# A change to a kernel

A Trainium2 kernel in raw Bass. Each change is traced through the code before it is run; then its result is given, and at the end why.

## The inputs

From the reference program:

~~~python
D_MODEL = 2048
BATCH = 1
SEQ = 512
DEPTH = 1
PLE_DIM = 256
D_CONV = D_MODEL // 2
CONV_K = 3
D_REC = D_MODEL // 2
HG_HEAD_DIM = 128
HG_HEADS = D_REC // HG_HEAD_DIM
HG_VDIM = D_REC // HG_HEADS
CHUNK = 64
EPS = 1e-6
LB_FLOOR = 1e-30
IN_SPLITS = [D_CONV, D_CONV, D_CONV, D_CONV,
             D_REC, D_REC, D_REC, D_REC,
             D_MODEL, D_MODEL]
IN_COLS = sum(IN_SPLITS)
ATTN_WIDTH = D_MODEL // 2
HEAD_DIM_ATTN = 128
N_HEADS_ATTN = ATTN_WIDTH // HEAD_DIM_ATTN
DILATION_PATTERNS = ((128, 1), (512, 4), (2048, 16))
RET_WIDTH = D_MODEL // 2
N_HEADS_RET = 4
RET_V_DIM = RET_WIDTH // N_HEADS_RET
RET_QK_DIM = RET_V_DIM // 2
RET_CHUNK = 128
MIX_WIDTH = ATTN_WIDTH + RET_WIDTH
IN_SPLIT_SIZES = (ATTN_WIDTH, ATTN_WIDTH, ATTN_WIDTH, ATTN_WIDTH,
                  N_HEADS_RET * RET_QK_DIM, N_HEADS_RET * RET_QK_DIM, RET_WIDTH, RET_WIDTH)
IN_PROJ_WIDTH = sum(IN_SPLIT_SIZES)
NORM_EPS = 1e-6
MASK_VALUE = -1e30
_drawn_inputs = setup_inputs
def setup_inputs(seed=0):
    out = dict(first_inputs(seed))
    for name, value in second_inputs(seed + 1).items():
        if name != "x":
            out[name + "_2"] = value
    return out
def setup_inputs(seed=0):
    import zlib
    import numpy as np
    out = dict(_drawn_inputs(seed))
    spreads = {}
    factors = {'norm_mix_g': 3.964,
     'hg_norm_g': 8.0,
     'ple_norm_g': 8.0,
     'final_norm_g': 2.703,
     'norm_gain_2': 8.0,
     'b_ada_2': 3.572,
     'final_gain_2': 2.844}
    for name, (base, spread) in spreads.items():
        noise = np.random.default_rng([zlib.crc32(name.encode()), seed]).standard_normal(out[name].shape)
        drawn = base * np.exp(spread * noise) if base else spread * noise
        out[name] = __import__('jax').numpy.asarray(drawn.astype(out[name].dtype))
    for name, factor in factors.items():
        out[name] = (out[name] * factor).astype(out[name].dtype)
    return out
~~~

## The kernel

This version passes the check below. Parts that the changes do not touch are left out, as marked.

~~~python
from collections import deque
import numpy as np
import concourse.bass as bass
from concourse import mybir
F32 = mybir.dt.float32
F32R = mybir.dt.float32r
F16 = mybir.dt.float16
U16 = mybir.dt.uint16
ALU = mybir.AluOpType
ACT = mybir.ActivationFunctionType
S = 512
D = 2048
# ... lines 13 to 18 left out
NRAW, NSPL = 4, 3
# ... lines 20 to 29 left out
class Signal:
    def __init__(self, nc, name, by=1):
        self.sem, self.by, self.n, self.at = nc.alloc_semaphore(name), by, 0, {}
    def step(self, *events):
        self.n += self.by
        for e in events:
            assert e not in self.at, e
            self.at[e] = self.n
        return self.by
class Engine:
    def __init__(self, e):
        self.e, self.met, self.table = e, {}, None
    def wait_ge(self, signal, value):
        if self.met.get(signal, 0) < value:
            self.e.wait_ge(signal.sem, value)
            self.met[signal] = value
# ... lines 46 to 79 left out
def idle(n):
    for _ in range(n):
        yield
class Turns:
    def __init__(self):
        self.chores, self.specials, self.pace, self.owed = deque(), deque(), 1.0, 0.0
# ... lines 86 to 99 left out
    def finish(self, queue):
        while queue:
            yield from self.piece(queue)
# ... lines 103 to 110 left out
def _plan():
    cg, bg, xa, za, q, fl, iv, og = [1024 * i for i in range(8)]
# ... lines 113 to 115 left out
    for half in range(2):
        for name, c in (("fl", fl), ("q", q), ("iv", iv), ("cg", cg), ("xa", xa), ("bg", bg), ("za", za)):
            add((name, half), "w_in", 0, 16, c + 512 * half)
    for half in range(2):
# ... lines 120 to 149 left out
LASTU = range(FIRST["out", 3], len(UNITS))
# ... lines 151 to 159 stand in the diff
    return min(n + AHEAD if n or k else 0, len(UNITS) - 1) + 1
def lo_upto(n, k):
    return hi_upto(n, k) if n < 2 else min(hi_upto(n, k), n + AHEAD + k % 2)
def load_upto(n, k):
    return min(lo_upto(n, k) + NRAW, len(UNITS))
def feed_upto(k, nk, ahead):
    return min((k if k < 2 else k - k % 2 + 1) + 1 + ahead, nk)
def build(nc, xT, pT, vec, logits, cst, masks, ident, w_in, w_a, w_b, w_o, w_gate, w_proj,
# ... lines 168 to 170 left out
    T, A, V, G, Y = (Engine(e) for e in (nc.tensor, nc.scalar, nc.vector, nc.gpsimd, nc.sync))
    base = 16512
    def sb(name, shape, dt, at):
        return nc.alloc_sbuf_tensor_at(name, [128] + shape, dt, offset=base + at)
# ... lines 175 to 177 left out
    XH = sb("XH", [16, 512], F32R, 40960)
    XL = sb("XL", [16, 512], F32R, 73728)
    C0 = 106496
# ... lines 181 to 185 left out
    VV = sb("V", [NVEC], F32, C0 + 3072)
# ... lines 187 to 189 left out
    W0 = C0 + 3680 + 4 * NVEC
# ... lines 191 to 194 left out
    def high_of(m):
# ... lines 196 to 220 stand in the diff
            return [(dense, ("unit", KEPT[0] - 1))]
        return [(dense, ("unit", m - NSPL))] * (m >= NSPL)
    def vcol(name, j):
        a, w = VEC[name]
        assert j < w
        return VV[:, a + j:a + j + 1]
# ... lines 227 to 229 left out
    bank = [nc.alloc_psum_tensor(f"bank{i}", [128, 512], F32) for i in range(8)]
    dense = Signal(nc, "dense_matmuls")
    side = Signal(nc, "side_matmuls")
    hi = Signal(nc, "weights_hi")
    lo = Signal(nc, "weights_lo")
    xhi = Signal(nc, "operand_hi")
    xlo = Signal(nc, "operand_lo")
    ev_a = Signal(nc, "bank_read_by_act")
    ev_d = Signal(nc, "bank_read_by_dve")
    act = Signal(nc, "act_work")
    dve = Signal(nc, "dve_work")
    pool = Signal(nc, "pool_work")
# ... lines 242 to 249 stand in the diff
    o_turned = Signal(nc, "heads_turned_by_sync", 16)
    o_turned2 = Signal(nc, "heads_turned_by_gpsimd", 16)
    spilled = Signal(nc, "x3_spilled", 16)
    ya_spilled = Signal(nc, "ya_spilled", 16)
# ... lines 254 to 259 left out
    banks = {}
# ... lines 261 to 269 left out
        banks[key] = b
# ... lines 271 to 275 left out
    def pe_dense(name, xh, xl, ready, swap=False, kmap=None, fed=False, cols=slice(0, 512)):
        nk = NK[name]
        mine = take(4, 0, NDENSE)
        banks[name] = mine
# ... lines 280 to 282 left out
        for k in range(nk):
# ... lines 284 to 291 left out
            for q, i, parts in work:
# ... lines 293 to 301 left out
                for j in parts:
# ... lines 303 to 312 left out
                    first, final = q == 0 and j == 0, q == nk - 1 and j == 2
# ... lines 314 to 322 left out
    def act_dense(name, feed=None, ahead=2):
        for k in range(NK[name]):
            n = FIRST[name] + k // 2
            while made["hi"] < hi_upto(n, k):
                m = made["hi"]
                made["hi"] += 1
                if m == 0:
                    yield from feed.upto(1)
                    A.wait_ge(ld["w0"], (yield ld["w0"], 0))
                    nc.scalar.copy(WH[:, 0, 0], RAW[:, 0, 0]).then_inc(hi.sem, hi.step("first"))
                    A.wait_ge(raw[0], (yield raw[0], 0))
                    nc.scalar.copy(WH[:, 0, 1], RAW[:, 0, 1]).then_inc(hi.sem, hi.step(0))
                    continue
                A.wait_ge(raw[m % NRAW], (yield raw[m % NRAW], m))
                for signal, event in split_free(m):
                    A.wait_ge(signal, (yield signal, event))
# ... lines 339 to 346 stand in the diff
                nc.scalar.copy(high_of(m), RAW[:, m % NRAW]).then_inc(hi.sem, hi.step(m))
# ... lines 348 to 352 left out
    def dve_dense(name, feed=None, ahead=2):
        for k in range(NK[name]):
            n = FIRST[name] + k // 2
            while made["lo"] < lo_upto(n, k):
                m = made["lo"]
                made["lo"] += 1
                if m == 0:
                    yield from feed.upto(1)
                    for k2, event in ((0, "first"), (1, 0)):
                        V.wait_ge(hi, (yield hi, event))
                        nc.vector.tensor_tensor(WL[:, 0, k2], RAW[:, 0, k2], WH[:, 0, k2].bitcast(F32), ALU.subtract
                                                ).then_inc(lo.sem, lo.step(event))
# ... lines 365 to 377 stand in the diff
                for signal, event in split_free(m):
                    V.wait_ge(signal, (yield signal, event))
                nc.vector.tensor_tensor(low_of(m), RAW[:, m % NRAW], high_of(m).bitcast(F32),
                                        ALU.subtract).then_inc(lo.sem, lo.step(m))
                if m + 1 in LASTU:
                    V.wait_ge(raw[(m + 1) % NRAW], (yield raw[(m + 1) % NRAW], m + 1))
# ... lines 384 to 430 left out
    def token_block(which, u):
        return {"11": (XH[:, u, FIRST_HALF], XL[:, u, FIRST_HALF]),
# ... lines 433 to 441 stand in the diff
        gone = [held[b] for b in mine]
        for i, b in enumerate(mine):
            held[b] = (ev_d if i else ev_a, (name, i))
        for u in range(8):
            n = FIRST[name] + u
            w = (n - SEVEN[0]) % 3
# ... lines 448 to 468 left out
    def gate_index(name):
        return name[1] + 4 * (name[0] == "gb")
    def quarter(out, half, tokens):
        return out[:, 2 * half:2 * half + 2, 256 * tokens:256 * tokens + 256]
    def seven_out_dve(name):
        out = OUT7[gate_index(name) % 2]
        product = {which: bank[banks[name][i]][:, :].rearrange("p (j t) -> p j t", j=2) for i, which in enumerate(PRODUCTS)}
# ... lines 476 to 502 stand in the diff
        if n < 2:
            A.wait_ge(o_spilled, (yield o_spilled, 0))
        else:
# ... lines 506 to 576 stand in the diff
            ins.then_inc(side.sem, side.step(event))
# ... lines 578 to 628 left out
    ST = sb("ST", [3, 128], F32, W0 + 89856)
# ... lines 630 to 635 stand in the diff
        A.wait_ge(ld["vec"], (yield ld["vec"], 0))
        for k in range(16):
            A.wait_ge(xload[k], (yield xload[k], 0))
            nc.scalar.activation(XH1[:, k], X0[:, k], ACT.Copy, scale=vcol("mix_g", k)
                                 ).then_inc(xhi.sem, xhi.step(("raw", k)))
# ... lines 641 to 660 left out
                op0=ALU.mult, op1=ALU.subtract).then_inc(xlo.sem, xlo.step(("raw", k)))
# ... lines 662 to 744 left out
    def forget_act(half):
        c0 = 4 * half
# ... lines 747 to 801 left out
        c0 = 4 * half
# ... lines 803 to 850 left out
        half = hh // 4
# ... lines 852 to 901 left out
            ins.then_inc(side.sem, side.step(("sums", hh)))
# ... lines 903 to 940 left out
        half = hh // 4
# ... lines 942 to 990 left out
    def hgrn_dve(i, hh):
        half = hh // 4
# ... lines 993 to 1026 left out
        def take_across(lev):
# ... lines 1028 to 1031 left out
            for odd in range(2):
                for p in range(2):
                    if lev == 6:
                        y, rows, cols, at = 64 * p + 32 * odd, slice(64 * p, 64 * p + 32), 64 * p + 32, 0
                    else:
                        y, rows, cols, at = 64 * odd + 32 * p, slice(32 * p, 32 * p + 32), 64, 64
                    src = b[y:y + 32, at:at + 2 * w].rearrange("p (c t) -> p c t", c=2)
                    dst = ATD[rows, odd::2, cols:cols + w]
# ... lines 1040 to 1153 left out
    def hgrn_sp(hh):
# ... lines 1155 to 1158 left out
        yield from turn_head(Y, nc.sync, hh, o_turned, BLOCKS[:8])
        yield
    YH = sb("YH", [8, 512], F32R, W0)
    YL = sb("YL", [8, 512], F32R, W0 + 16384)
# ... lines 1163 to 1173 stand in the diff
    def conv_dve(half):
        for i in range(4):
            j = 4 * half + i
            V.wait_ge(ev_d, (yield ev_d, (("xa", half), i)))
            nc.vector.tensor_scalar(YA[:, j], CGB[:, i, 0:512], vcol("conv", j), None, ALU.mult
# ... lines 1179 to 1185 left out
            nc.vector.scalar_tensor_tensor(out=YA[:, j], in0=CGB[:, i, 2:514], scalar=vcol("conv", 16 + j),
                                           in1=YA[:, j], op0=ALU.mult, op1=ALU.add
# ... lines 1188 to 1193 stand in the diff
            if i > 1:
                A.wait_ge(dve, (yield dve, ("silu", name, i - 2)))
# ... lines 1196 to 1218 stand in the diff
        for k in range(len(made_by)):
# ... lines 1220 to 1222 left out
            nc.scalar.copy(dst[:, k], src[:, k]).then_inc(xhi.sem, xhi.step((tag, k)))
            yield
    def split_dve(tag, dst, src, high, n):
        for k in range(n):
# ... lines 1227 to 1229 left out
            nc.vector.tensor_tensor(dst[:, k], src[:, k], high[:, k].bitcast(F32), ALU.subtract
                                    ).then_inc(xlo.sem, xlo.step((tag, k)))
# ... lines 1232 to 1234 left out
    GATES_GONE = [(dense, ("unit", SEVEN[-1]))] * 8
    O_GONE = [(dense, ("unit", FIRST["wb", 3] + j // 2)) for j in range(8)] + GATES_GONE
    M_MADE = [(dve, ("m", j)) for j in range(16)]
    def load_c(q):
# ... lines 1239 to 1276 stand in the diff
        if q:
            A.wait_ge(dve, (yield dve, ("c", q - 1)))
        else:
# ... lines 1280 to 1309 stand in the diff
        V.wait_ge(dve, (yield dve, ("ada", 191)))
# ... lines 1311 to 1322 left out
    AC = sb("AC", [2, 512], F32, W0 + 45056)
    GT = sb("GT", [4, 512], F32, W0 + 81920)
# ... lines 1325 to 1434 left out
    YY = sb("Y", [16, 512], F32, W0 + 32768)
# ... lines 1436 to 1636 left out
        half, j = h // 4, h % 4
# ... lines 1638 to 1654 left out
        half, j = h // 4, h % 4
# ... lines 1656 to 1858 left out
        turns = pe_turns
# ... lines 1860 to 1865 left out
        for half in range(2):
# ... lines 1867 to 1904 left out
        for half in range(2):
# ... lines 1906 to 1910 left out
        for half in range(2):
# ... lines 1912 to 1995 left out
    def act_program():
        turns = act_turns
# ... lines 1998 to 2002 left out
        for half in range(2):
# ... lines 2004 to 2028 left out
            for i in range(4):
                A.wait_ge(dense, (yield dense, (("cg", half), i)))
                A.wait_ge(dve, (yield dve, ("lf", half, 3)))
                nc.scalar.copy(CGB[:, i, 2:], bank[banks["cg", half][i]][:, :]
                               ).then_inc(ev_a.sem, ev_a.step((("cg", half), i)))
            yield from act_dense(("xa", half))
# ... lines 2035 to 2049 stand in the diff
                    turns.chores.append(idle(7))
# ... lines 2051 to 2058 stand in the diff
            yield from act_dense(("wa", g), None if g else ya_feed, 4)
        m_feed = Feed(split_act("m", XH, M, M_MADE, O_GONE))
        for g in range(4):
            if g == 3:
                turns.chores.append(rows_of(m_feed, 16))
            yield from act_dense(("wb", g))
        yield from m_feed.upto(8)
        for g in range(4):
# ... lines 2067 to 2072 stand in the diff
                    nc.scalar.copy(PH[:, k], PR[:, k]).then_inc(xhi.sem, xhi.step(("p", k)))
            for i in range(4):
                j = 4 * g + i
                A.wait_ge(ev_d, (yield ev_d, (("wo", g), i)))
                if j == 0:
                    dst = AC[:, 0]
                    A.wait_ge(xlo, (yield xlo, ("o", 7)))
                else:
                    dst = GT[:, i]
# ... lines 2082 to 2087 left out
        turns.pace = 1.0
# ... lines 2089 to 2112 left out
                                     ).then_inc(ev_a.sem, ev_a.step((("gate", g), i)))
# ... lines 2114 to 2146 left out
        for half in range(2):
# ... lines 2148 to 2157 left out
        for half in range(2):
# ... lines 2159 to 2252 left out
                             ).then_inc(act.sem, act.step("s3"))
# ... lines 2254 to 2327 left out
            nc.sync.dma_start(ov[:, k:k + n], XO[:, k:k + n]).then_inc(stored.sem, stored.step(("early", k)))
# ... lines 2329 to 2380 left out
    def dve_program():
        turns = dve_turns
# ... lines 2383 to 2389 left out
        for half in range(2):
# ... lines 2391 to 2422 left out
                                        ).then_inc(ev_d.sem, ev_d.step((("bg", half), i)))
# ... lines 2424 to 2438 stand in the diff
                    turns.chores.append(idle(7))
# ... lines 2440 to 2447 stand in the diff
            yield from dve_dense(("wa", g), None if g else ya_feed, 4)
            for i in range(4):
                V.wait_ge(dense, (yield dense, (("wa", g), i)))
                V.wait_ge(ld[f"sga{g}"], (yield ld[f"sga{g}"], 0))
                nc.vector.tensor_tensor(M[:, 4 * g + i], M[:, 4 * g + i], bank[banks["wa", g][i]][:, :], ALU.mult
                                        ).then_inc(ev_d.sem, ev_d.step((("wa", g), i)))
        m_feed = Feed(split_dve("m", XL, M, XH, 16))
        for g in range(4):
# ... lines 2456 to 2458 left out
            for i in range(4):
                j = 4 * g + i
                V.wait_ge(dense, (yield dense, (("wb", g), i)))
                V.wait_ge(ld["sgb"], (yield ld["sgb"], g))
# ... lines 2463 to 2465 left out
                V.wait_ge(ev_d, (yield ev_d, (("wa", g), i)))
                nc.vector.tensor_tensor(M[:, j], M[:, j], SG[:, i], ALU.add).then_inc(dve.sem, dve.step(("m", j)))
# ... lines 2468 to 2482 stand in the diff
        turns.pace = 1.0
# ... lines 2484 to 2526 left out
        for half in range(2):
# ... lines 2528 to 2532 left out
        for half in range(2):
# ... lines 2534 to 2576 left out
    def pool_program():
# ... lines 2578 to 2580 left out
        for hh in range(8):
            if hh:
                G.wait_ge(act, (yield act, ("low", hh - 1, 8)))
                nc.gpsimd.memset(RR[:, :], 0.0).then_inc(pool.sem, pool.step(("r", hh)))
                yield from turn_keys(G, nc.gpsimd, hh - 1, keys_turned2, BLOCKS[8:])
                yield from turn_head(G, nc.gpsimd, hh - 1, o_turned2, BLOCKS[8:])
            else:
# ... lines 2588 to 2595 stand in the diff
                G.wait_ge(pool, (yield pool, ("acc1", j - 1)))
            nc.gpsimd.tensor_tensor(AC[:, 0], AC[:, 0], GT[:, j % 4], ALU.add
                                    ).then_inc(pool.sem, pool.step(("acc1", j)))
        for j in range(1, 12):
            for u in range(2):
                G.wait_ge(act, (yield act, ("sq2u", u, j)))
# ... lines 2602 to 2609 left out
                            ).then_inc(ld["cst"].sem, ld["cst"].step("first"))
        nc.gpsimd.dma_start(CM[:, :, :], cst[:, 2 * TOEP:].rearrange("p (a b) -> p a b", a=3)
                            ).then_inc(ld["cst"].sem, ld["cst"].step(0))
# ... lines 2613 to 2625 left out
    def sp():
        turns = sp_turns
# ... lines 2628 to 2643 left out
        for half in range(2):
# ... lines 2645 to 2674 left out
        def reload_rest():
# ... lines 2676 to 2679 left out
            for n in (6, 7):
                Y.wait_ge(gates_spilled[n % 2], (yield gates_spilled[n % 2], n))
            nc.sync.dma_start(O[:, :, :], o_dram).then_inc(ld["o"].sem, ld["o"].step(0))
            yield from idle(4)
            Y.wait_ge(xlo, (yield xlo, ("ya", 7)))
# ... lines 2685 to 2690 stand in the diff
            yield
            Y.wait_ge(ev_d, (yield ev_d, (("wb", g - 1), 3)))
# ... lines 2693 to 2708 stand in the diff
            if g:
                turns.chores.append(next_gate(g))
            yield from sp_dense(("wb", g))
        yield from turns.finish(turns.chores)
        Y.wait_ge(dense, (yield dense, (("wb", 3), 3)))
# ... lines 2714 to 2729 left out
        turns.pace = 1.0
# ... lines 2731 to 2755 left out
                              ).then_inc(ld["gate"].sem, ld["gate"].step(j))
        nc.sync.dma_start(GN[:, :], fg2row.partition_broadcast(128)).then_inc(ld["gain"].sem, ld["gain"].step(0))
# ... lines 2758 to 2765 left out
def constants():
# ... lines 2767 to 2769 left out
    cst = np.concatenate([np.maximum(d, 0), np.maximum(-d, 0), d >= 0, d <= 0, count], 1).astype(np.float16)
# ... lines 2771 to 2775 left out
    return cst, np.concatenate(masks, 1).astype(np.uint16), np.eye(128, dtype=np.float32)
def kernel(**inputs):
# ... lines 2778 to 2786 left out
    cst, masks, ident = constants()
# ... lines 2788 to 2802 left out
    early, late = np.split(r.results[0]["out"], [384 * D])
    return np.concatenate([early.reshape(128, 16, 384).transpose(2, 1, 0).reshape(384, D), late.reshape(128, D)], 0)[None]
~~~

## The check

Each version is built for the chip and then run in the instruction-level simulator with its race detector on. The run must end, and the outputs must be finite and agree with the reference within bounds. A version can fail by a data race, a semaphore race, a deadlock, NaN or inf, wrong values, a read of memory that it has not written, or a refusal by the build. The simulator fills memory that was never written with NaN and refuses most reads of bytes that still belong to an earlier tile.

## Change 1, to the kernel above

~~~diff
--- before.py
+++ after.py
@@ -151,9 +151,10 @@
 KORDER = list(range(8, 16)) + list(range(8))
 SEVEN = range(FIRST["ga", 0], FIRST["wa", 0])
 PRODUCTS = ("11", "12", "s2", "s3", "s1", "s4", "22")
-SLOT = {"11": 0, "12": 1, "22": 2, "s1": 3, "s2": 4, "s3": 5, "s4": 6}
+SLOT = {"11": 0, "12": 1, "22": 2, "s3": 3, "s1": 4, "s2": 5, "s4": 6}
 FIRST_HALF, SECOND_HALF = slice(0, 256), slice(256, 512)
-ADA_EARLY, ADA_PACE = 96, 0.9
+NADA, ADA_PACE = 7, 1.6
+ADA_ZONES = (28, 98)
 def hi_upto(n, k):
     if n < 2:
         return k + 1
@@ -196,25 +197,27 @@
         return KEPT_H[:, m - KEPT[0]] if m in KEPT else WH[:, m % NSPL]
     def low_of(m):
         return KEPT_L[:, m - KEPT[0]] if m in KEPT else WL[:, m % NSPL]
-    WH7 = [sb(f"WH7_{u}", [7, 256], F32R, at) for u, at in enumerate((W0 + 24576, 16384, W0 + 80896))]
-    WL7 = [sb(f"WL7_{u}", [7, 256], F32R, at) for u, at in enumerate((W0 + 73728, 23552, W0 + 92160))]
+    WH7 = [sb(f"WH7_{u}", [7, 256], F32R, at) for u, at in enumerate((W0 + 24576, W0 + 80896, 16384))]
+    WL7 = [sb(f"WL7_{u}", [7, 256], F32R, at) for u, at in enumerate((W0 + 73728, W0 + 92160, 23552))]
     SUMS = [sb(f"SUMS{u}", [4, 256], F32, at) for u, at in enumerate((W0 + 88064, 30720))]
-    HF = [sb(f"HF{u}", [4, 256], F32, at) for u, at in enumerate((W0 + 80896, W0 + 24576))]
+    HF = [sb(f"HF{u}", [6, 256], F32, at) for u, at in enumerate((W0 + 81920, W0 + 24576))]
+    T2 = sb("T2", [8, 256], F32, W0 + 73728)
     TXH = sb("TXH", [3, 8, 256], F32R, W0)
     TXL = sb("TXL", [3, 8, 256], F32R, W0 + 49152)
     OUT7 = [sb(f"OUT7_{u}", [4, 512], F32, W0 + 32768 + 8192 * u) for u in range(2)]
+    def sums_of(m):
+        n = m - SEVEN[0]
+        return SUMS[0 if n < 2 else (n + 1) % 2]
     def raw_blocks(m):
         return RAW[:, m % NRAW].rearrange("p a (b c) -> p (a b) c", c=256)
     def split_free(m):
         if m in SEVEN:
             n = m - SEVEN[0]
-            if n == 1:
-                return [(dense, ("unit", SEVEN[0] - 1))]
-            if n < 3:
-                return [(xlo, ("t2", 7)), (dve, ("silu", ("og", 1), 3))] if n else [(xlo, ("t2", 7))]
-            return [(dense, ("unit", m - 3))]
+            if n < 2:
+                return [(xlo, ("t2", 7))]
+            return [(dense, ("unit", m - 3 if n > 2 else SEVEN[0] - 1))]
         if m - SEVEN[-1] in (1, 2, 3):
-            return [(dense, ("unit", SEVEN[-3])), (lo, SEVEN[-1]), (dve, ("ada", ADA_EARLY - 1))]
+            return [(dense, ("unit", SEVEN[-2])), (lo, SEVEN[-1])]
         if m in KEPT:
             return [(xlo, ("y", KORDER[-1])), (side, ("ao", 7))]
         if m in LASTU:
@@ -242,8 +245,8 @@
     raw = [Signal(nc, f"raw{i}", 16) for i in range(NRAW)]
     ld = {name: Signal(nc, f"load_{name}", 16) for name in
           ("vec", "log", "idn", "msk", "x0", "x1", "x2", "x4", "x7", "x11", "w0", "ya0", "ya1", "ya2", "ya3", "o", "sga0",
-           "sga1", "sga2", "sga3", "sgb", "early0", "early1", "xt0", "xt1", "xt2", "xt3", "p", "cst",
-           "ada0", "ada1", "ada2", "c", "x3_0", "x3_1", "x3_2", "x3_3", "gate", "gain")}
+           "sga1", "sga2", "sga3", "sgb", "xt0", "xt1", "xt2", "xt3", "p", "cst",
+           "ada0", "ada1", "ada2", "ada3", "ada4", "ada5", "ada6", "c", "x3_0", "x3_1", "x3_2", "x3_3", "gate", "gain")}
     stored = Signal(nc, "out_stored", 16)
     keys_turned = Signal(nc, "keys_turned_by_sync", 16)
     keys_turned2 = Signal(nc, "keys_turned_by_gpsimd", 16)
@@ -339,8 +342,8 @@
                 if m in SEVEN:
                     u = (m - SEVEN[0]) % 3
                     nc.scalar.copy(WH7[u][:, 0:3], raw_blocks(m)[:, 0:3]).then_inc(hi.sem, hi.step(("plain", m)))
-                    A.wait_ge(pool, (yield pool, ("s4", m)))
-                    nc.scalar.copy(WH7[u][:, 3:7], SUMS[m % 2][:, :, :]).then_inc(hi.sem, hi.step(m))
+                    A.wait_ge(dve, (yield dve, ("s4", m)))
+                    nc.scalar.copy(WH7[u][:, 3:7], sums_of(m)[:, :, :]).then_inc(hi.sem, hi.step(m))
                     continue
                 if m in LASTU:
                     A.wait_ge(dve, (yield dve, ("gated_weights", m)))
@@ -365,13 +368,17 @@
                     continue
                 if m in SEVEN:
                     u = (m - SEVEN[0]) % 3
+                    if m - SEVEN[0] < 3:
+                        yield from weight_sums_dve(m)
+                    if m - SEVEN[0] > 1 and m + 1 in SEVEN:
+                        yield from weight_sums_dve(m + 1)
                     V.wait_ge(hi, (yield hi, ("plain", m)))
                     for signal, event in split_free(m):
                         V.wait_ge(signal, (yield signal, event))
                     nc.vector.tensor_tensor(WL7[u][:, 0:3], raw_blocks(m)[:, 0:3], WH7[u][:, 0:3].bitcast(F32),
                                             ALU.subtract).then_inc(lo.sem, lo.step(("plain", m)))
                     V.wait_ge(hi, (yield hi, m))
-                    nc.vector.tensor_tensor(WL7[u][:, 3:7], SUMS[m % 2][:, :, :], WH7[u][:, 3:7].bitcast(F32),
+                    nc.vector.tensor_tensor(WL7[u][:, 3:7], sums_of(m)[:, :, :], WH7[u][:, 3:7].bitcast(F32),
                                             ALU.subtract).then_inc(lo.sem, lo.step(m))
                     continue
                 V.wait_ge(hi, (yield hi, m))
@@ -433,9 +440,9 @@
                 "12": (XH[:, u + 8, FIRST_HALF], XL[:, u + 8, FIRST_HALF]),
                 "s4": (XH[:, u + 8, SECOND_HALF], XL[:, u + 8, SECOND_HALF]),
                 "s2": (XH[:, u, SECOND_HALF], XL[:, u, SECOND_HALF]),
-                "s1": (TXH[:, 0, u], TXL[:, 0, u]),
-                "s3": (TXH[:, 1, u], TXL[:, 1, u]),
-                "22": (TXH[:, 2, u], TXL[:, 2, u])}[which]
+                "22": (TXH[:, 0, u], TXL[:, 0, u]),
+                "s1": (TXH[:, 1, u], TXL[:, 1, u]),
+                "s3": (TXH[:, 2, u], TXL[:, 2, u])}[which]
     def seven_pe(name):
         mine = take(7, 0, 8)
         banks[name] = mine
@@ -476,27 +483,25 @@
         at = {which: (name, i) for i, which in enumerate(PRODUCTS)}
         V.wait_ge(ev_a, (yield ev_a, at["11"]))
         V.wait_ge(dense, (yield dense, at["s2"]))
-        nc.vector.tensor_tensor(quarter(out, 1, 0), quarter(out, 0, 0), product["s2"], ALU.add
+        nc.vector.tensor_tensor(quarter(out, 1, 0), product["s2"], quarter(out, 0, 0), ALU.subtract
                                 ).then_inc(ev_d.sem, ev_d.step(at["s2"]))
         nc.vector.tensor_tensor(quarter(out, 0, 0), quarter(out, 0, 0), product["12"], ALU.add
                                 ).then_inc(ev_d.sem, ev_d.step(at["12"]))
-        V.wait_ge(dense, (yield dense, at["s3"]))
+        V.wait_ge(dense, (yield dense, at["s1"]))
         V.wait_ge(ev_d, (yield ev_d, at["s2"]))
-        nc.vector.tensor_tensor(quarter(out, 1, 1), quarter(out, 1, 0), product["s3"], ALU.add
-                                ).then_inc(ev_d.sem, ev_d.step(at["s3"]))
-        V.wait_ge(dense, (yield dense, at["s1"]))
         nc.vector.tensor_tensor(quarter(out, 0, 1), quarter(out, 1, 0), product["s1"], ALU.add
                                 ).then_inc(ev_d.sem, ev_d.step((name, "u4")))
+        nc.vector.tensor_tensor(quarter(out, 1, 0), quarter(out, 1, 0), product["s3"], ALU.subtract
+                                ).then_inc(ev_d.sem, ev_d.step(at["s3"]))
+        V.wait_ge(ev_d, (yield ev_d, at["s3"]))
+        nc.vector.tensor_tensor(quarter(out, 1, 1), quarter(out, 1, 0), product["s1"], ALU.add
+                                ).then_inc(ev_d.sem, ev_d.step(at["s1"]))
         V.wait_ge(dense, (yield dense, at["s4"]))
-        V.wait_ge(ev_d, (yield ev_d, (name, "u4")))
-        nc.vector.tensor_tensor(quarter(out, 0, 1), quarter(out, 0, 1), product["s4"], ALU.add
+        nc.vector.tensor_tensor(quarter(out, 0, 1), product["s4"], quarter(out, 0, 1), ALU.subtract
                                 ).then_inc(ev_d.sem, ev_d.step(at["s4"]))
         V.wait_ge(dense, (yield dense, at["22"]))
-        nc.vector.tensor_tensor(quarter(out, 1, 0), quarter(out, 1, 1), product["22"], ALU.add
+        nc.vector.tensor_tensor(quarter(out, 1, 0), quarter(out, 1, 0), product["22"], ALU.subtract
                                 ).then_inc(ev_d.sem, ev_d.step(at["22"]))
-        V.wait_ge(ev_d, (yield ev_d, at["22"]))
-        nc.vector.tensor_tensor(quarter(out, 1, 1), quarter(out, 1, 1), product["s1"], ALU.add
-                                ).then_inc(ev_d.sem, ev_d.step(at["s1"]))
     def seven_out_act(name):
         out, n = OUT7[gate_index(name) % 2], gate_index(name)
         A.wait_ge(dense, (yield dense, (name, 0)))
@@ -506,71 +511,96 @@
             A.wait_ge(gates_spilled[n % 2], (yield gates_spilled[n % 2], n - 2))
         nc.scalar.copy(quarter(out, 0, 0), bank[banks[name][0]][:, :].rearrange("p (j t) -> p j t", j=2)
                        ).then_inc(ev_a.sem, ev_a.step((name, 0)))
-        for half, last in enumerate(("s4", "s1")):
+    def seven_gate_act(name):
+        out, n = OUT7[gate_index(name) % 2], gate_index(name)
+        yield
+        for half, last in enumerate(("s4", "22")):
             A.wait_ge(ev_d, (yield ev_d, (name, PRODUCTS.index(last))))
             A.use(SIG)
             nc.scalar.activation(out[:, 2 * half:2 * half + 2], out[:, 2 * half:2 * half + 2], ACT.Sigmoid
                                  ).then_inc(act.sem, act.step(("gate", n, half)))
+            yield
         A.wait_ge(act, (yield act, ("gate", n, 1)))
         nc.scalar.dma_start(gates_dram[:, 4 * n:4 * n + 4], out[:, :, :]
                             ).then_inc(gates_spilled[n % 2].sem, gates_spilled[n % 2].step(n))
     def token_sums_dve():
+        yield from idle(7)
         V.wait_ge(dve, (yield dve, ("o", 7)))
         V.wait_ge(o_turned, (yield o_turned, 7))
         V.wait_ge(o_turned2, (yield o_turned2, 7))
-        V.wait_ge(ya_spilled, (yield ya_spilled, 0))
-        for u in range(10):
+        def split(k):
+            if k == 0:
+                V.wait_ge(ya_spilled, (yield ya_spilled, 0))
+            V.wait_ge(xhi, (yield xhi, ("t", k)))
+            nc.vector.tensor_tensor(TXL[:, :, k], HF[k % 2][:, 3:6], TXH[:, :, k].bitcast(F32), ALU.subtract
+                                    ).then_inc(xlo.sem, xlo.step(("t", k)))
+        def split_second(k):
+            V.wait_ge(xhi, (yield xhi, ("t2", k)))
+            nc.vector.tensor_tensor(XL[:, k, SECOND_HALF], T2[:, k], XH[:, k, SECOND_HALF].bitcast(F32),
+                                    ALU.subtract).then_inc(xlo.sem, xlo.step(("t2", k)))
+        for u in range(8):
+            t = HF[u % 2]
             if u > 1:
-                k = u - 2
-                V.wait_ge(xhi, (yield xhi, ("t", k)))
-                nc.vector.tensor_tensor(TXL[:, :, k], HF[k % 2][:, 0:3], TXH[:, :, k].bitcast(F32), ALU.subtract
-                                        ).then_inc(xlo.sem, xlo.step(("t", k)))
-                V.wait_ge(xhi, (yield xhi, ("t2", k)))
-                nc.vector.tensor_tensor(XL[:, k, SECOND_HALF], HF[k % 2][:, 3], XH[:, k, SECOND_HALF].bitcast(F32),
-                                        ALU.subtract).then_inc(xlo.sem, xlo.step(("t2", k)))
-            if u < 8:
-                if u > 1:
-                    V.wait_ge(xlo, (yield xlo, ("t2", u - 2)))
-                nc.vector.tensor_tensor(HF[u % 2][:, :, :].rearrange("p (a b) c -> p a (b c)", a=2),
-                                        XH[:, u:u + 9:8].bitcast(F32), XL[:, u:u + 9:8].bitcast(F32), ALU.add
-                                        ).then_inc(dve.sem, dve.step(("rows", u)))
-            yield
+                V.wait_ge(xlo, (yield xlo, ("t", u - 2)))
+            nc.vector.tensor_tensor(t[:, 0:4].rearrange("p (a b) c -> p a (b c)", a=2),
+                                    XH[:, u:u + 9:8].bitcast(F32), XL[:, u:u + 9:8].bitcast(F32), ALU.add
+                                    ).then_inc(dve.sem, dve.step(("rows", u)))
+            yield
+            V.wait_ge(dve, (yield dve, ("rows", u)))
+            nc.vector.tensor_tensor(t[:, 4:6], t[:, 1:4:2], t[:, 0:2], ALU.subtract
+                                    ).then_inc(dve.sem, dve.step(("t1", u)))
+            V.wait_ge(dve, (yield dve, ("t1", u)))
+            nc.vector.tensor_tensor(T2[:, u], t[:, 3], t[:, 4], ALU.subtract).then_inc(dve.sem, dve.step(("t2", u)))
+            V.wait_ge(dve, (yield dve, ("t2", u)))
+            nc.vector.tensor_tensor(t[:, 3], T2[:, u], t[:, 2], ALU.subtract).then_inc(dve.sem, dve.step(("t4", u)))
+            if u < 4:
+                yield
+            if u:
+                yield from split(u - 1)
+            if u == 4:
+                yield from split_second(0)
+            if u > 4:
+                yield from split_second(2 * u - 9)
+                yield from split_second(2 * u - 8)
+            yield
+        yield from split(7)
+        yield from split_second(7)
     def token_sums_act():
+        yield from idle(7)
         A.wait_ge(dve, (yield dve, ("o", 7)))
-        yield
-        for k in range(8):
-            A.wait_ge(pool, (yield pool, ("t2", k)))
-            A.wait_ge(pool, (yield pool, ("t4", k)))
-            nc.scalar.copy(TXH[:, :, k], HF[k % 2][:, 0:3]).then_inc(xhi.sem, xhi.step(("t", k)))
+        def split_second(k):
             A.wait_ge(dense, (yield dense, ("unit", FIRST["og", 1] + k // 2)))
-            nc.scalar.copy(XH[:, k, SECOND_HALF], HF[k % 2][:, 3]).then_inc(xhi.sem, xhi.step(("t2", k)))
-            yield
-    def token_sums_pool():
-        for k in range(8):
-            t = HF[k % 2]
-            G.wait_ge(dve, (yield dve, ("rows", k)))
-            nc.gpsimd.tensor_tensor(t[:, 0], t[:, 1], t[:, 0], ALU.subtract).then_inc(pool.sem, pool.step(("t1", k)))
-            G.wait_ge(pool, (yield pool, ("t1", k)))
-            nc.gpsimd.tensor_tensor(t[:, 1], t[:, 3], t[:, 1], ALU.subtract).then_inc(pool.sem, pool.step(("t3", k)))
-            G.wait_ge(pool, (yield pool, ("t3", k)))
-            nc.gpsimd.tensor_tensor(t[:, 3], t[:, 3], t[:, 0], ALU.subtract).then_inc(pool.sem, pool.step(("t2", k)))
-            G.wait_ge(pool, (yield pool, ("t2", k)))
-            nc.gpsimd.tensor_tensor(t[:, 2], t[:, 2], t[:, 3], ALU.subtract).then_inc(pool.sem, pool.step(("t4", k)))
-    def weight_sums_pool():
-        for m in SEVEN:
-            a11, a12, a22, a21 = (raw_blocks(m)[:, i] for i in range(4))
-            s1, s2, s3, s4 = (SUMS[m % 2][:, i] for i in range(4))
-            G.wait_ge(raw[m % NRAW], (yield raw[m % NRAW], m))
-            if m - SEVEN[0] > 1:
-                G.wait_ge(lo, (yield lo, m - 2))
-            elif m % 2:
-                G.wait_ge(dense, (yield dense, ("unit", SEVEN[0] - 1)))
-            nc.gpsimd.tensor_tensor(s1, a21, a22, ALU.add).then_inc(pool.sem, pool.step(("s1", m)))
-            nc.gpsimd.tensor_tensor(s3, a11, a21, ALU.subtract).then_inc(pool.sem, pool.step(("s3", m)))
-            G.wait_ge(pool, (yield pool, ("s1", m)))
-            nc.gpsimd.tensor_tensor(s2, s1, a11, ALU.subtract).then_inc(pool.sem, pool.step(("s2", m)))
-            G.wait_ge(pool, (yield pool, ("s2", m)))
-            nc.gpsimd.tensor_tensor(s4, a12, s2, ALU.subtract).then_inc(pool.sem, pool.step(("s4", m)))
+            nc.scalar.copy(XH[:, k, SECOND_HALF], T2[:, k]).then_inc(xhi.sem, xhi.step(("t2", k)))
+        for u in range(8):
+            yield
+            if u < 4:
+                yield
+            A.wait_ge(dve, (yield dve, ("t4", u)))
+            nc.scalar.copy(TXH[:, :, u], HF[u % 2][:, 3:6]).then_inc(xhi.sem, xhi.step(("t", u)))
+            if u == 4:
+                yield from split_second(0)
+            if u > 4:
+                yield from split_second(2 * u - 9)
+                yield from split_second(2 * u - 8)
+            yield
+        yield from split_second(7)
+    def weight_sums_dve(m):
+        blocks, sums = raw_blocks(m), sums_of(m)
+        V.wait_ge(raw[m % NRAW], (yield raw[m % NRAW], m))
+        if m - SEVEN[0] == 2:
+            V.wait_ge(dense, (yield dense, ("unit", SEVEN[0] - 1)))
+        elif m - SEVEN[0] in (0, 1):
+            V.wait_ge(xlo, (yield xlo, ("t", 7)))
+            if m != SEVEN[0]:
+                V.wait_ge(lo, (yield lo, m - 1))
+        else:
+            V.wait_ge(lo, (yield lo, m - 2))
+        nc.vector.tensor_tensor(sums[:, 0:2], blocks[:, 0:3:2], blocks[:, 3:4].broadcast_to([128, 2, 256]), ALU.add
+                                ).then_inc(dve.sem, dve.step(("s13", m)))
+        V.wait_ge(dve, (yield dve, ("s13", m)))
+        nc.vector.tensor_tensor(sums[:, 2], sums[:, 1], blocks[:, 0], ALU.add).then_inc(dve.sem, dve.step(("s2", m)))
+        V.wait_ge(dve, (yield dve, ("s2", m)))
+        nc.vector.tensor_tensor(sums[:, 3], blocks[:, 1], sums[:, 2], ALU.add).then_inc(dve.sem, dve.step(("s4", m)))
     def ones_sum(out, src, event=None, start=True, stop=True):
         ins = nc.tensor.matmul(out[:, :], ONES, src, start=start, stop=stop)
         if event:
@@ -630,6 +660,7 @@
     ZK = sb("ZK", [12, 32], F32, W0 + 89856)
     KEYS = sb("KEYS", [512], F32, W0 + 91392)
     TMP = sb("TMP", [2, 512], F32, W0 + 94464)
+    TMP_LAST = [sb(f"TMP_LAST{u}", [512], F32, at) for u, at in enumerate((C0 + 1024, W0 + 99328))]
     ATD = AT[:, :].rearrange("p (c x) -> p c x", x=128)
     CH = [slice(128 * c, 128 * c + 128) for c in range(4)]
     def feed_raw_act():
@@ -1163,11 +1194,10 @@
     M = sb("M", [16, 512], F32, W0 + 49152)
     SG = sb("SG", [4, 512], F32, W0 + 81920)
     AST = sb("AST", [3, 512], F32, W0 + 90112)
+    ASX = [sb(f"ASX{u}", [4, 512], F32, W0 + at) for u, at in enumerate((81920, 32768, 24576))]
     CB = sb("CB", [2, 512], F32, W0 + 96256)
     PART = sb("PART", [192], F32, W0 + 100352)
     SGT = sb("SGT", [512], F32, C0 + 1024)
-    ASTE = sb("ASTE", [2, 512], F32, 34816)
-    CBE = sb("CBE", [512], F32, 38912)
     ya_dram = nc.dram_tensor("ya_dram", [128, 8, 512], F32, kind="Internal").ap()
     o_dram = nc.dram_tensor("o_dram", [128, 8, 512], F32, kind="Internal").ap()
     gates_dram = nc.dram_tensor("gates_dram", [128, 32, 512], F32, kind="Internal").ap()
@@ -1188,6 +1218,8 @@
                                            ).then_inc(dve.sem, dve.step(("conv", j)))
             yield
             yield
+    def silu_tmp(name, i):
+        return TMP_LAST[i % 2][:, :] if name == ("og", 1) else TMP[:, i % 2]
     def silu_act(name, tmp):
         for i in range(4):
             A.wait_ge(dense, (yield dense, (name, i)))
@@ -1196,23 +1228,24 @@
             elif name in tmp:
                 A.wait_ge(dve, (yield dve, ("silu", tmp[name], i + 2)))
             A.use(SIG)
-            nc.scalar.activation(TMP[:, i % 2], bank[banks[name][i]][:, :], ACT.Sigmoid
+            nc.scalar.activation(silu_tmp(name, i), bank[banks[name][i]][:, :], ACT.Sigmoid
                                  ).then_inc(act.sem, act.step(("silu", name, i)))
     def silu_dve(name, dst, ready=()):
         for i in range(4):
             V.wait_ge(act, (yield act, ("silu", name, i)))
-            nc.vector.tensor_tensor(TMP[:, i % 2], TMP[:, i % 2], bank[banks[name][i]][:, :], ALU.mult
+            tmp = silu_tmp(name, i)
+            nc.vector.tensor_tensor(tmp, tmp, bank[banks[name][i]][:, :], ALU.mult
                                     ).then_inc(ev_d.sem, ev_d.step((name, i)))
             V.wait_ge(ev_d, (yield ev_d, (name, i)))
             if name[0] == "og":
                 j = 4 * name[1] + i
                 V.wait_ge(o_turned, (yield o_turned, j))
                 V.wait_ge(o_turned2, (yield o_turned2, j))
-                nc.vector.scalar_tensor_tensor(out=dst[i], in0=dst[i], scalar=vcol("hg_g", j), in1=TMP[:, i % 2],
+                nc.vector.scalar_tensor_tensor(out=dst[i], in0=dst[i], scalar=vcol("hg_g", j), in1=tmp,
                                                op0=ALU.mult, op1=ALU.mult).then_inc(dve.sem, dve.step(("silu", name, i)))
             else:
                 V.wait_ge(ready[i][0], (yield ready[i]))
-                nc.vector.tensor_tensor(dst[i], dst[i], TMP[:, i % 2], ALU.mult
+                nc.vector.tensor_tensor(dst[i], dst[i], tmp, ALU.mult
                                         ).then_inc(dve.sem, dve.step(("silu", name, i)))
     SILU_BEFORE = {("za", 1): ("za", 0), ("og", 0): ("za", 1), ("og", 1): ("og", 0)}
     def split_act(tag, dst, src, made_by, gone=None):
@@ -1239,38 +1272,31 @@
         nc.sync.dma_start(c_row(q), crow[:, 512 * q:512 * q + 512].partition_broadcast(128)
                           ).then_inc(ld["c"].sem, ld["c"].step(q))
     def c_row(q):
-        return CBE[:, :] if 48 * q < ADA_EARLY else CB[:, q % 2]
+        return CB[:, q % 2]
     def ada_row(n):
-        return ASTE[:, n % 2] if n < ADA_EARLY else AST[:, n % 3]
+        u = n % NADA
+        return AST[:, u] if u < 3 else ASX[sum(n >= z for z in ADA_ZONES)][:, u - 3]
     def ada_loaded(n):
-        return ld[f"early{n % 2}"] if n < ADA_EARLY else ld[f"ada{n % 3}"]
+        return ld[f"ada{n % NADA}"]
     def load_ada(n):
+        if n >= NADA:
+            Y.wait_ge(dve, (yield dve, ("ada", n - NADA)))
+        if n >= ADA_ZONES[0]:
+            Y.wait_ge(xlo, (yield xlo, ("o", 7)))
+        if n >= ADA_ZONES[1]:
+            Y.wait_ge(dense, (yield dense, (("wa", 3), 3)))
         nc.sync.dma_start(ada_row(n), w_ada[n]).then_inc(ada_loaded(n).sem, ada_loaded(n).step(n))
-    def early_ada_sp():
-        Y.wait_ge(dense, (yield dense, ("unit", SEVEN[0] - 1)))
+    def ada_sp():
+        Y.wait_ge(dense, (yield dense, ("unit", SEVEN[-1])))
         load_c(0)
-        for n in range(2):
-            load_ada(n)
-        yield
-        for n in range(ADA_EARLY):
-            Y.wait_ge(dve, (yield dve, ("ada", n)))
-            if n + 2 < ADA_EARLY:
-                load_ada(n + 2)
-            if n == 47:
-                load_c(1)
-            yield
-    def late_ada_sp():
-        Y.wait_ge(dense, (yield dense, ("unit", SEVEN[-1])))
-        load_c(2)
-        for n in range(ADA_EARLY, ADA_EARLY + 3):
-            load_ada(n)
-        yield
-        for n in range(ADA_EARLY, 192):
-            if n + 3 < 192:
-                Y.wait_ge(dve, (yield dve, ("ada", n)))
-                load_ada(n + 3)
-            if n == ADA_EARLY + 8:
-                load_c(3)
+        for n in range(NADA):
+            yield from load_ada(n)
+        load_c(1)
+        yield
+        for n in range(NADA, 192):
+            yield from load_ada(n)
+            if n in (48 + NADA, 96 + NADA):
+                load_c(n // 48 + 1)
             yield
     def c_act(q):
         A.wait_ge(ld["c"], (yield ld["c"], q))
@@ -1280,30 +1306,21 @@
             A.wait_ge(dve, (yield dve, ("silu", ("og", 1), 3)))
         A.use(SIG)
         nc.scalar.activation(SGT[:, :], c_row(q), ACT.Sigmoid).then_inc(act.sem, act.step(("c", q)))
-    def ada_act(first, last):
-        yield from c_act(first // 48)
-        yield
-        for n in range(first, last):
-            if n == 48:
-                yield from c_act(1)
-            if n == 120:
-                yield from c_act(3)
+    def ada_act():
+        for n in range(192):
+            if n in (0, 4, 70, 118):
+                yield from c_act((n + 46) // 48)
             yield
     def c_dve(q):
         V.wait_ge(act, (yield act, ("c", q)))
         nc.vector.tensor_tensor(c_row(q), c_row(q), SGT[:, :], ALU.mult).then_inc(dve.sem, dve.step(("c", q)))
-    def ada_dve(first, last):
-        yield from c_dve(first // 48)
-        yield
-        for n in range(first, last):
-            q = n // 48
-            if n == 48:
-                yield from c_dve(1)
-            if n == 128:
-                yield from c_dve(3)
+    def ada_dve():
+        for n in range(192):
+            if n in (0, 20, 80, 130):
+                yield from c_dve((n + 40) // 48)
             V.wait_ge(ada_loaded(n), (yield ada_loaded(n), n))
-            V.wait_ge(dve, (yield dve, ("c", q)))
-            nc.vector.tensor_tensor_reduce(ada_row(n), ada_row(n), c_row(q), 1.0, 0.0, ALU.mult, ALU.add,
+            V.wait_ge(dve, (yield dve, ("c", n // 48)))
+            nc.vector.tensor_tensor_reduce(ada_row(n), ada_row(n), c_row(n // 48), 1.0, 0.0, ALU.mult, ALU.add,
                                            PART[:, n:n + 1]).then_inc(dve.sem, dve.step(("ada", n)))
             yield
     def modulation_dve():
@@ -2035,15 +2052,13 @@
             yield from act_dense(("bg", half))
             yield from act_dense(("za", half))
             yield from silu_act(("za", half), SILU_BEFORE)
+        turns.chores.append(token_sums_act())
         yield from act_dense(("og", 0))
         yield from silu_act(("og", 0), SILU_BEFORE)
-        turns.specials.append(token_sums_act())
         yield from act_dense(("og", 1))
         yield from turns.finish(turns.specials)
         yield from silu_act(("og", 1), SILU_BEFORE)
         ya_feed = Feed(split_act("ya", YH, YA, YA_MADE))
-        turns.specials.append(ada_act(0, ADA_EARLY))
-        turns.pace = ADA_PACE
         for name in ("ga", "gb"):
             for g in range(4):
                 if name == "gb" and g == 3:
@@ -2051,8 +2066,9 @@
                     turns.chores.append(rows_of(ya_feed, 2))
                 yield from act_dense((name, g))
                 yield from seven_out_act((name, g))
-        yield from turns.finish(turns.specials)
-        turns.specials.append(ada_act(ADA_EARLY, 192))
+                turns.specials.append(seven_gate_act((name, g)))
+        turns.specials.append(ada_act())
+        turns.pace = ADA_PACE
         for g in range(4):
             if g == 1:
                 turns.chores.append(rows_of(Feed(split_act("o", XH, O, O_MADE, GATES_GONE)), 8))
@@ -2067,6 +2083,7 @@
             yield from act_dense(("wo", g), None if g else m_feed)
             if g == 0:
                 A.wait_ge(ld["p"], (yield ld["p"], 0))
+                A.wait_ge(dve, (yield dve, ("ada", ADA_ZONES[1] - 1)))
                 A.wait_ge(xlo, (yield xlo, ("o", 7)))
                 A.wait_ge(dense, (yield dense, (("wb", 3), 3)))
                 for k in range(2):
@@ -2424,15 +2441,13 @@
             yield from dve_dense(("za", half))
             yield from silu_dve(("za", half), [YA[:, 4 * half + i] for i in range(4)],
                                 [(ev_d, (("bg", half), i)) for i in range(4)])
+        turns.chores.append(token_sums_dve())
         yield from dve_dense(("og", 0))
         yield from silu_dve(("og", 0), [O[:, i] for i in range(4)])
-        turns.specials.append(token_sums_dve())
         yield from dve_dense(("og", 1))
         yield from turns.finish(turns.specials)
         yield from silu_dve(("og", 1), [O[:, 4 + i] for i in range(4)])
         ya_feed = Feed(split_dve("ya", YL, YA, YH, 8))
-        turns.specials.append(ada_dve(0, ADA_EARLY))
-        turns.pace = ADA_PACE
         for name in ("ga", "gb"):
             for g in range(4):
                 if name == "gb" and g == 3:
@@ -2440,8 +2455,8 @@
                     turns.chores.append(rows_of(ya_feed, 2))
                 yield from dve_dense((name, g))
                 yield from seven_out_dve((name, g))
-        yield from turns.finish(turns.specials)
-        turns.specials.append(ada_dve(ADA_EARLY, 192))
+        turns.specials.append(ada_dve())
+        turns.pace = ADA_PACE
         for g in range(4):
             if g == 1:
                 turns.chores.append(rows_of(Feed(split_dve("o", XL, O, XH, 8)), 8))
@@ -2468,15 +2483,20 @@
         yield from m_feed.upto(8)
         for g in range(4):
             yield from dve_dense(("wo", g), None if g else m_feed)
+            if g == 3:
+                yield from turns.finish(turns.specials)
             if g == 0:
                 for k in range(2):
                     V.wait_ge(xhi, (yield xhi, ("p", k)))
+                    V.wait_ge(dve, (yield dve, ("ada", ADA_ZONES[1] - 1)))
                     nc.vector.tensor_tensor(PL[:, k], PR[:, k], PH[:, k].bitcast(F32), ALU.subtract
                                             ).then_inc(xlo.sem, xlo.step(("p", k)))
             for i in range(4):
                 j = 4 * g + i
                 V.wait_ge(dense, (yield dense, (("wo", g), i)))
                 V.wait_ge(ld[f"xt{g}"], (yield ld[f"xt{g}"], 0))
+                if g == 3:
+                    V.wait_ge(dve, (yield dve, ("ada", 191)))
                 nc.vector.tensor_tensor(X1[:, j], XT[:, j], bank[banks["wo", g][i]][:, :], ALU.add
                                         ).then_inc(ev_d.sem, ev_d.step((("wo", g), i)))
         yield from turns.finish(turns.specials)
@@ -2588,8 +2608,6 @@
                 nc.gpsimd.memset(RR[:, :], 0.0).then_inc(pool.sem, pool.step(("r", hh)))
         yield from turn_keys(G, nc.gpsimd, 7, keys_turned2, BLOCKS[8:])
         yield from turn_head(G, nc.gpsimd, 7, o_turned2, BLOCKS[8:])
-        yield from token_sums_pool()
-        yield from weight_sums_pool()
         for j in range(1, 16):
             G.wait_ge(act, (yield act, ("sq1", j)))
             if j > 1:
@@ -2685,6 +2703,7 @@
             for g in range(1, 4):
                 load_gate(ld[f"sga{g}"], 0, M[:, 4 * g:4 * g + 4], g)
                 yield from idle(4)
+            Y.wait_ge(dve, (yield dve, ("ada", ADA_ZONES[0] - 1)))
             load_gate(ld["sgb"], 0, SG[:, :, :], 4)
             yield
         def next_gate(g):
@@ -2693,16 +2712,14 @@
             load_gate(ld["sgb"], g, SG[:, :, :], 4 + g)
             yield
         turns.chores.append(spill_heads())
-        turns.specials.append(early_ada_sp())
-        turns.pace = ADA_PACE
         for name in ("ga", "gb"):
             for g in range(4):
                 if name == "gb" and g == 3:
                     turns.chores.append(reload_ya())
                     turns.chores.append(reload_rest())
                 yield from sp_dense((name, g))
-        yield from turns.finish(turns.specials)
-        turns.specials.append(late_ada_sp())
+        turns.specials.append(ada_sp())
+        turns.pace = ADA_PACE
         for g in range(4):
             yield from sp_dense(("wa", g))
         for g in range(4):
~~~

### Trace

1. The hunks, in order.
 - SLOT is reordered. ADA_EARLY gives way to NADA=7, pace 1.6 and zones (28, 98).
 - WH7/WL7 buffers 1 and 2 swap places. HF grows to 6 rows, T2 and `sums_of` are new, and `split_free` changes.
 - The early0/early1 signals go and ada3 to ada6 arrive.
 - The splits of SEVEN units read `sums_of(m)` and wait on dve ("s4", m). The weight sums move to DVE.
 - `token_block` is reindexed. The recombination signs and order change in `seven_out_dve`.
 - The gate sigmoid and spill become a deferred special.
 - Token sums move from Pool to DVE.
 - TMP_LAST and ASX are added. ASTE and CBE are removed, so `c_row` is always CB[q%2].
 - `ada_sp`, `ada_act` and `ada_dve` are rewritten as one stream each.
 - Programs are requeued, waits are added around P, X1 and SG, and Pool loses two generators.

2. Algebra of the tokens. HF rows 0..3 are B11, B12, B21, B22. `t[:, 4:6] = t[:, 1:4:2] - t[:, 0:2]` gives T1=B12-B11 and T3=B22-B12. T2=B22-T1, and row 3 becomes T4=T2-B21. Rows 3:6 are (T4, T1, T3), and `token_block` maps 22, s1, s3 to 0, 1, 2. These agree.

3. Algebra of the weights. The raw blocks are a11, a12, a22, a21. Sums 0..3 are s3=a11+a21, s1=a22+a21, s2=s1+a11, s4=a12+s2, and SLOT 3..6 is s3, s1, s2, s4. Does the changed sign need a changed host?
 - q11 = s2T2 - a11B11 - s3T3 + s1T1. Coefficient of a11: T2-B11-T3=0. Of a21: T2-T3+T1=B12. Of a22: T2+T1=B22.
 - q10 drops s1T1 and subtracts a22T4. Coefficient of a21: B11. Of a22: T2-T4=B21.
 - q01 = s4B22 - (s2T2 - a11B11 + s1T1). Coefficient of a11: B12. Of a12: B22. Of a21 and a22: 0.
 All four quarters are right with the unchanged host.

4. Recombination order. q01 reads q10 after the ev_d "s2" wait. The in-place q10 subtraction follows on the same engine. The wait on at["s3"] also covers "u4", because ev_d counts in issue order. s4 and 22 then read finished quarters. PE emits s2, s3, s1, so the dense "s1" wait covers s3. The sigmoid of half 1 waits on "22", the last event, which lies after "s1".

5. Bytes relative to W0.
 - T2 is 73728..81920, HF0 81920..88064, SUMS0 88064..92160, WL7_1 92160..99328, and TMP_LAST1 starts at 99328.
 - WH7_0 (24576..31744) covers HF1. WL7_0 covers T2, and WH7_1 (80896..88064) covers the end of T2 and HF0. Units 0 and 1 wait for xlo ("t2", 7), issued after ("t", 7), which closes these.
 - TMP (94464..98560) overlaps WL7_1. DVE consumed the TMP of og 0 earlier, and og 1 uses TMP_LAST.
 - The earlier tenants of C0+1024 are in left-out lines.

6. End of SEVEN. If there are 64 units, n=62 uses buffer 2 at 16384 and SUMS1, since (62+1)%2=1. The following ordinary units wait on ("unit", SEVEN[-2]) and lo SEVEN[-1]. Those match the new last users.

7. SUMS reuse. n=1 reuses SUMS0 after lo of n=0, and lo of n=0 waited on hi of n=0. n=3 waits on lo of n=1. n=2 writes SUMS1 after unit SEVEN[0]-1. All are ordered.

8. Ada ring. Row n is reused after ("ada", n-7).
 - ASX0 shares SG's bytes, and the SG load waits for ada 27.
 - ASX1 waits for xlo ("o", 7), and P waits for ada 97.
 - ASX2 (24576..32768) covers part of YL, and its loads wait for the last wa matmul. X1 of g=3 waits for ada 191.
 - Could SP block on ada 27 before it has issued load 27? The pacing rule and some of the preceding idles are in left-out lines, so this stays undecided.

9. Rows of c. `load_c(2)` at n=55 follows the wait for ada 48, so CB[0] is no longer read. `load_c(3)` at n=103 follows ada 96. The byte reuse is safe. The ACT indices 0, 4, 70, 118 give q=0..3, and the DVE indices 0, 20, 80, 130 give the same.

10. The semaphore of those rows. Every `load_c` increments the single `ld["c"]` by 16. The new code runs `load_c(0)`, then `for n in range(NADA): yield from load_ada(n)`, then `load_c(1)`. What waits lie between the two? In `load_ada` the first test is `if n >= NADA`, false for 0..6; the zone tests at 28 and 98 are false too. No wait is issued, so SP launches load 1 without knowing that load 0 has landed.

11. The reader. `c_act(0)` executes `A.wait_ge(ld["c"], ...)` for event 0, value 16. With two loads in flight, part of each DMA's +1s can sum to 16. The Trainium skill, on why a DMA increments by 16, says two in-flight DMAs sharing one semaphore can pass the first wait before the first has landed, and that completion is not FIFO per issuing engine. The seven loads between use ada0..ada6 and order nothing on c.

12. Did removed lines order this? Formerly `load_c(1)` ran at n==47 after `Y.wait_ge(dve, ... ("ada", n))`. That ada step had consumed c row 0, so load 0 had ended. `load_c(2)` and `load_c(3)` likewise followed consumed work. The removal of that wait is real. Could `Engine.met` or c_act close it from the other side? Nothing makes SP wait for ACT's ("c", 0) before load 1, so it stays open. The visible Pool pair on ld["cst"] also shares a semaphore, but whether its event "first" is waited on is left out.

13. Other new signals. ada0..ada6 each have one load in flight, because load n waits for ("ada", n-7). gates_spilled alternates by parity with a wait for n-2. Both are clean.

14. Weighing. The algebra, the buffer lifetimes and the recombination hold in the printed lines. The possible scheduling deadlock around ada 27 cannot be settled. The fault that follows from printed lines is the wait of value 16 on `ld["c"]`, which increments of load 0 and load 1 can both meet. The forecast is a semaphore race there.

Verdict before the run: it fails with a semaphore race (chance of passing: 27 in 100).

### Result

The version failed with a semaphore race.

~~~text
SemaphoreRace: Activation (I-12400) waits for semaphore $149 load_c >= 16, which can be met by SP (I-12335) (incremented it to 16) and also by SP (I-12343) (incremented it to 32): on hardware the wait may pass after either.
~~~

## Trying a fix

Steps 10 and 11 found this. SP I-12335 is `load_c(0)`, raising `load_c` to 16; I-12343, after seven row loads, is `load_c(1)`, raising it to 32. Activation I-12400 is `c_act(0)`. Repair: order load 1 after that wait, through the ("ada", 0) wait already in `load_ada(NADA)`.

~~~diff
--- before.py
+++ after.py
@@ -1292,9 +1292,8 @@
         for n in range(NADA):
             yield from load_ada(n)
-        load_c(1)
         yield
         for n in range(NADA, 192):
             yield from load_ada(n)
-            if n in (48 + NADA, 96 + NADA):
+            if n in (NADA, 48 + NADA, 96 + NADA):
                 load_c(n // 48 + 1)
             yield
~~~

At n=7, `load_ada` waits for ("ada", 0), which follows DVE ("c", 0), ACT ("c", 0) and its wait. So the increment to 32 is ordered after the wait for 16; 7 // 48 + 1 is 1. No wait is added. Load 1 comes one turn later, while ACT needs it only at index 4, so a deadlock there is unlikely. The wait for ada 27 before the SG load, and byte overlaps in left-out lines, remain risks. Chance of passing: 77 in 100.

The patched version passed the check.

The pass bears out the cause. The patch cures the fault, since the second c load now follows the wait that the first must meet, through a wait that SP already had. It gives up the overlap of `load_c(1)` with `load_c(0)`. A wait for act ("c", 0) before `load_c(1)` would order the pair too (not run). The patched version was not run on a chip.

## Why change 1 failed

The rule that decides the case comes from the message and from the Trainium skill on DMA semaphores: increments of two DMAs in flight can together make 16 before the first has landed. What protected these lines before was the wait for ("ada", n) ahead of `load_c(1)` at `n == 47`. On a chip the sigmoid could read part of CB[0] stale (not run).

The trace in hindsight. The forecast was right, by the true cause. Steps 10 to 12 decided it and hold. The recount agrees on the T and s algebra, the W0 ranges, the load points n = 55 and 103, and the c indices 0, 4, 70, 118 and 0, 20, 80, 130. The pass of the patched version settles, in the simulator, the doubt of step 8 about SP blocking on ada 27 and the doubts about `ld["cst"]` and C0+1024. These rested on left-out lines.

To carry over. When a change moves a DMA earlier or merges load streams, check for each shared completion semaphore on which some wait asks for the value of the first load alone that the issuing queue still waits, before the second load, on something that implies that the first load's wait was passed, or that the first load's own increments have all arrived. Either order is enough. Ring waits that start only at n >= depth give no order in the prologue.
